# A change to a kernel

A Trainium2 kernel in raw Bass. Each change is traced through the code before it is run; then its result is given, and at the end why.

## The inputs

From the reference program:

~~~python
D_MODEL = 1024
BATCH = 1
SEQ = 256
DEPTH = 2
HEAD_DIM = 64
N_HEADS_TOTAL = D_MODEL // HEAD_DIM
N_HEADS_A = N_HEADS_TOTAL // 4
N_HEADS_B = N_HEADS_TOTAL // 4
N_HEADS_C = N_HEADS_TOTAL // 2
N_KV_C = N_HEADS_C // 4
N_IDX_HEADS = 4
IDX_DIM = HEAD_DIM
TOPK_MAX = 256
WINDOW = 128
BLOCK = 128
ROPE_THETA = 10000.0
NORM_EPS = 1e-6
MIX_WIDTH = N_HEADS_TOTAL * HEAD_DIM
D_FF = -(-8 * D_MODEL // (3 * 256)) * 256
_COLS = (N_HEADS_A * HEAD_DIM, HEAD_DIM, HEAD_DIM,
         N_IDX_HEADS * IDX_DIM, IDX_DIM, N_IDX_HEADS,
         N_HEADS_B * HEAD_DIM, N_HEADS_B * HEAD_DIM, N_HEADS_B * HEAD_DIM,
         N_HEADS_C * HEAD_DIM, N_KV_C * HEAD_DIM, N_KV_C * HEAD_DIM)
IN_COLS = sum(_COLS)
CTX_LEN = 256
GRID_W = 64
EPS = 1e-6
A_HEADS = 4
A_QK = 128
A_V = 256
A_WIDTH = A_HEADS * A_V
A_CHUNK = 64
F_BIAS_LO = 3.0
F_BIAS_HI = 6.0
B_HEADS = 8
B_QK = 64
B_V = 128
B_WIDTH = B_HEADS * B_V
B_QBLOCK = 128
ROPE_AXIS_DIM = B_QK // 2
C_GROUPS = 4
N_BRANCH = 3
def setup_inputs(seed=0):
    out = dict(first_inputs(seed))
    for name, value in second_inputs(seed + 1).items():
        if name != "x":
            out[name + "_2"] = value
    return out
def setup_inputs(seed=0):
    import zlib
    import numpy as np
    out = dict(_drawn_inputs(seed))
    spreads = {}
    factors = {'ln1': 3.11,
     'ln2': 6.24,
     'qn_a': 8.0,
     'kn_a': 8.0,
     'qn_c': 8.0,
     'kn_c': 8.0,
     'sinks': 8.0,
     'g_out': 5.735,
     'norm_w_2': 8.0,
     'b_ada_2': 3.649,
     'a_norm_w_2': 8.0,
     'q_norm_w_2': 8.0,
     'k_norm_w_2': 8.0,
     'lambda_q1_2': 8.0,
     'lambda_k1_2': 8.0,
     'lambda_q2_2': 6.339,
     'lambda_k2_2': 8.0,
     'subln_w_2': 8.0}
    for name, (base, spread) in spreads.items():
        noise = np.random.default_rng([zlib.crc32(name.encode()), seed]).standard_normal(out[name].shape)
        drawn = base * np.exp(spread * noise) if base else spread * noise
        out[name] = jnp.asarray(drawn.astype(out[name].dtype))
    for name, factor in factors.items():
        out[name] = (out[name] * factor).astype(out[name].dtype)
    return out
~~~

## The kernel

This version passes the check below. Parts that the changes do not touch are left out, as marked.

~~~python
import numpy as np
import concourse.bass as bass
from concourse import mybir
from contextlib import ExitStack
P = 128
T = 256
D = 1024
KC = D // P
DEPTH = 2
D_FF = 2816
FC = D_FF // P
BEGUN = 1
# ... lines 13 to 18 left out
V_UNITS, QK_UNITS, WO_UNITS, FF_UNITS, DOWN_UNITS = 4, 16, KC, 2 * FC, 3 * KC
# ... lines 20 to 62 left out
CONST, COMMON_W = _places([("ident", P), ("ones", P), ("heads", P)])
FIRST_CONST, FIRST_W = _places([("rot", P), ("cos", T), ("sin", T), ("causal", 2 * T), ("strict", 2 * T),
                                ("band", 2 * T)])
SECOND_CONST, SECOND_W = _places([("axrot", P), ("axcos", T), ("axsin", T), ("lower", P), ("upper", P),
# ... lines 67 to 73 left out
def constants():
    f = np.float32
    first, second = np.zeros((P, COMMON_W + FIRST_W), f), np.zeros((P, COMMON_W + SECOND_W), f)
# ... lines 77 to 120 left out
def build(nc, stream, mods, consts, consts2, par1, par2, lam, ccols, xT, ctxT, outT):
# ... lines 122 to 130 left out
    XX = sb("XX", [P, KC, 2 * T])
    with nc.sbuf_tensor("ARF", [P, 16416], f32) as ARF:
        pass
    AR = sb("AR", [P, 16416], f32r)
    WH = sb("WH", [P, 4, KC, P], f32r)
    WL = sb("WL", [P, 4, KC, P], f32r)
# ... lines 137 to 144 left out
    M2 = sb("M2", [P, DEPTH, MOD2, 2])
    A2 = sb("A2", [P, DEPTH, KC, 2])
    COL = sb("COL", [P, 64])
    EPSC = sb("EPSC", [P, 2])
    UC = sb("UC", [P, 8, 4])
    LM = sb("LM", [P, 2 * DEPTH + 2 * DEPTH])
    LR = sb("LR", [P, 2, DEPTH])
    BC = sb("BC", [P, 2, 8])
    QN = sb("QN", [P, 3, 64])
    QV2 = M1[:, :, :].rearrange("p a b -> p (a b)")[:, 0:64]
    OC = P1[:, :, :].rearrange("p a b -> p (a b)")[:, 0:16 * KC].rearrange("p (i a b) -> p i a b", i=4, a=KC)
# ... lines 156 to 160 left out
    ident, ones, heads = const("ident"), const("ones"), const("heads")
# ... lines 162 to 195 left out
    SQ = work(7168, KC, T)
# ... lines 197 to 201 left out
    QRS, QV = work(22336, 2, 3, 4), work(22360, 2, 3, 4)
    TOP = work(22384, 2, 8)
    H2 = AR[:, 0:8192].rearrange("p (s k t) -> p s k t", s=2, k=KC)
# ... lines 205 to 209 left out
    SQ2 = work(12288, KC, 2 * T)
# ... lines 211 to 226 left out
    NX2, RS2 = work(16384, KC, 2 * T), work(20480, 2, 2 * T)
# ... lines 228 to 237 left out
    PS = ctx.enter_context(nc.psum_tensor("PS", [P, 8, 512], f32))
# ... lines 239 to 243 left out
    unit_done = sem("unit_done")
# ... lines 245 to 248 left out
    mod_used, group_read, mods_ready = (sem(n) for n in ("mod_used", "group_read", "mods_ready"))
    dve_chain, act_chain = sem("dve_chain"), sem("act_chain")
    cexp, cact = sem("cexp"), sem("cact")
    sq_done, sum_done, rstd_done = sem("sq_done"), sem("sum_done"), sem("rstd_done")
    sq_added, ctx_sq, ctx_added = sem("sq_added"), sem("ctx_sq"), sem("ctx_added")
    nx_done, nhi_done, norm_done = sem("nx_done"), sem("nhi_done"), sem("norm_done")
# ... lines 255 to 295 left out
    def earlier(u):
        layer = (FIRST_UNITS - DOWN_UNITS + KC) // 4
# ... lines 298 to 321 left out
    def looped(eng, base, count, step, body):
        with eng.Fori(0, count // step) as i:
            for j in range(step):
                body(i, j)
# ... lines 326 to 362 left out
        parts, last = unit_cuts(l), 8 * per_head(l) - 1
# ... lines 364 to 384 left out
    def score_runs(d, l):
        runs = []
        for (c, a), n in cells(d, l).items():
            at = score_at(c, a, l)
            if runs and runs[-1][1] + runs[-1][2] * P == at:
                runs[-1][2] += 1
            else:
# ... lines 392 to 416 stand in the diff
                else:
                    feature_unit(b, i, j, moving, n)
            for j in range(2, 8):
                qk(0, j)
            token_pair(st["av"], 0, 0, H2, 0, 4)
            pe.wait_ge(gdve, l + 1)
# ... lines 423 to 429 left out
            for j in (2, 4, 6):
                token_pair(st["av"], 0, j, H2, 0, 4)
# ... lines 432 to 440 left out
            def head_scores(h):
                if h:
                    pe.wait_ge(weighted, 8 * l + 2 * h)
                for c in range(4):
                    a = max(2 * l, 2 * (c // 2))
                    at = score_at(c, a, l)
                    out, keys = FLAT[:, at:at + (4 - a) * P], slice(c * P, (c + 1) * P)
# ... lines 448 to 469 left out
            def gate_unit(x):
# ... lines 471 to 473 left out
                feature_unit(u, 0, 0, moving, n, bank=7 if x % 2 else 3)
# ... lines 475 to 493 left out
            feature_unit(st["amerge"], 0, 0, moving, n)
# ... lines 495 to 505 left out
            def merge(b, branch, count=16):
                def pair(i, j):
                    if j % 2:
                        feature_unit(b, i, j, ymoving, n, (y_done, (3 * l + branch) * KC))
                    else:
                        feature_unit(b, i, j, moving, n)
                looped(pe, b, count, 4, pair)
            b = st["amerge"]
            for j in range(1, 4):
                if j % 2:
                    feature_unit(b, 0, j, ymoving, n, (y_done, 3 * l * KC))
                else:
                    feature_unit(b, 0, j, moving, n)
# ... lines 519 to 543 left out
            for x in range(8):
                feature_unit(st["bq"], 0, x, moving, n)
# ... lines 546 to 548 left out
            for x in range(8):
                feature_unit(st["bk"], 0, x, all_moving, 2 * T)
# ... lines 551 to 566 left out
            def score(f):
# ... lines 568 to 571 left out
                for m in range(2):
                    rows = slice(64 * m, 64 * m + 64)
# ... lines 574 to 594 left out
            def piece(x, begin, end):
# ... lines 596 to 602 left out
                for k in range(begin, end):
                    pe.matmul(out, WH[:, u % 4, k, :], moving[:, 0, k, :], start=(k == 0), stop=False)
                    pe.matmul(out, WH[:, u % 4, k, :], moving[:, 1, k, :], start=False, stop=False)
                    last = pe.matmul(out, WL[:, u % 4, k, :], moving[:, 0, k, :], start=False, stop=(k == KC - 1))
                if end == KC:
                    last.then_inc(unit_done, 1)
# ... lines 609 to 634 left out
            for x in range(4):
                token_pair(st["cu"], 0, 2 * x, H2, 2 * l, 4)
# ... lines 637 to 664 left out
            looped(pe, st["cz"], 8, 4, lambda i, j: feature_unit(st["cz"], i, j, moving, n))
            merge(st["cmerge"], 2)
            looped(pe, st["out"], 8, 4, lambda i, j: feature_unit(st["out"], i, j, moving, n, (a_done, l * KC)))
# ... lines 668 to 687 left out
                if x >= 2:
                    cosine(l, 8 + x - 2)
            cosine(l, 14)
            cosine(l, 15)
            first = st["bv"] + 4
        lows(first, total)
# ... lines 694 to 706 stand in the diff
                last.then_inc(nhi_done, 1)
            def copied(b, dst, lo, scale=1.0):
                def body(i, j):
                    done(b, i, j)
                    bank = (b + j) % 4
                    act.activation(dst[:, bass.ds(4 * i + j, 1), lo:], PS[:, bank:bank + 1, 0:2 * T - lo],
# ... lines 713 to 734 left out
            u = st["ag"]
            done(u, 0, 0)
            act.activation(GT, PS[:, u % 4, :], ACT.Identity,
                           bias=P2[:, l, PAR2["bif"]:PAR2["bif"] + 1]).then_inc(bank_read[u % 4], 1)
# ... lines 739 to 751 left out
            act.activation(CF[0:4, :, :], CF[0:4, :, :], ACT.Ln, bias=EPSC[0:4, 1:2]).then_inc(gprep, 1)
# ... lines 753 to 778 left out
            def decays(e):
# ... lines 780 to 785 left out
                for c in range(4):
                    bias = UC[:, 4 * d + c, h:h + 1]
                    if c >= 2 * l:
                        last = act.activation(EBF[:, d, at[c, c], :], NMD[:, d, c * P:(c + 1) * P], ACT.Exp, bias=bias)
                    for y, z in beyond(d, c, l):
                        last = act.activation(EBF[:, d, at[c, y]:at[c, y] + z - y, :].rearrange("p a b -> p (a b)"),
                                              NMS[:, d, y * P:z * P], ACT.Exp, bias=bias)
                last.then_inc(decayed, 1)
            def high(e):
                d, cut = e % 2, slice(0, len(cells(e % 2, l)))
# ... lines 796 to 806 left out
            def squares(h):
# ... lines 808 to 810 left out
                for a in range(2 * l, 4):
                    ins = act.activation(WASTE[:, a, :], HT[:, h, a, :], ACT.Square, accum_out=MSQ[:, h, a:a + 1])
# ... lines 813 to 849 left out
            def merge(name, branch, last=None):
# ... lines 851 to 861 left out
                looped(act, b, 12, 4, body)
# ... lines 863 to 870 left out
            def projected(b, x, dst, lo, gain, place):
# ... lines 872 to 876 left out
                act.activation(SQB[:, x % 2, lo:], PS[:, bank, 0:2 * T - lo], ACT.Square).then_inc(bank_read[bank], 1)
# ... lines 878 to 902 left out
            def exps(f):
# ... lines 904 to 908 left out
                for m in range(2):
                    at = 16 * q + 2 * h + m
                    sums = BC[:, f % 2, 5:6] if m else OC[:, 0, h, q:q + 1]
                    last = act.activation(PB[:, f % 2, m, 0:keys], PS[:, 2 * (f % 2) + m, 0:keys], ACT.Exp,
                                          bias=BC[:, f % 2, 2 + m:3 + m], scale=QN[:, 1, at:at + 1], accum_out=sums)
# ... lines 914 to 917 left out
            def head_squares(h):
                if h >= 2:
                    act.wait_ge(sum2, 8 * l + h - 1)
                act.activation(SQH[:, h % 2, t0:], PS[:, 6 + h % 2, t0:], ACT.Square).then_inc(sq2, 1)
# ... lines 922 to 977 left out
            def acc_high(k):
                act.wait_ge(acc_done, (2 * l + 1) * KC + k + 1 + BEGUN)
                act.activation(H2[:, 0, k, t0:], ACC[:, k, t0:], ACT.Copy).then_inc(ahi, 1)
# ... lines 981 to 986 left out
            else:
                for k in range(KC):
                    if k < KC - 1:
                        next_high(st["out"], 0, k)
                    evicted(act, st["out"] + k)
                    squared(XX[:, k, :], SQ2[:, k, :])
                next_high(st["out"], 0, KC - 1)
        for l in range(DEPTH):
            layer(l)
# ... lines 996 to 1019 stand in the diff
            chain(dve.tensor_scalar(CMX[0:64, :, :], NX2[0:64, 0:2, :], 0.0, None, ALU.mult))
            chain(dve.tensor_copy(VH[:, :, :, T:T + 2], ones[:, 0:32].rearrange("p (b h c) -> p b h c", b=4, h=4)))
            chain(dve.tensor_tensor(PICK, ident[:, 0:4], ident[:, 32:36], ALU.add))
            def scan_forward(dst, src, other, op):
                chain.wait()
                chain(dve.tensor_tensor_scan(dst[0:4, 0, :], src[0:4, 0, :], other(slice(0, 2 * T), 0), 0.0, op, op))
            def scan_back(dst, src, other, op):
                chain(dve.tensor_tensor_scan(dst[0:4, 1, 0:T][:, ::-1], src[0:4, 1, 0:T][:, ::-1],
                                             other(slice(0, T), 1)[:, ::-1], 0.0, op, op))
                chain.wait()
                chain(dve.tensor_tensor_scan(dst[0:4, 1, T:][:, ::-1], src[0:4, 1, T:][:, ::-1],
                                             other(slice(T, 2 * T), 1)[:, ::-1], dst[0:4, 1, 0:1], op, op))
            none, same = (lambda cut, d: TG[0:4, d, cut]), (lambda cut, d: GI[0:4, d, cut])
            def gates(x):
                if x == 1:
                    dve.wait_ge(gprep, l + 1)
                    chain.wait()
                    chain(dve.scalar_tensor_tensor(GF[0:4, :, :], GF[0:4, :, :], 0.0, CF[0:4, :, :], ALU.min,
                                                   ALU.subtract))
# ... lines 1039 to 1041 left out
                if x == 3:
                    chain.wait()
                    chain(dve.tensor_tensor(GI[0:4, :, :], GI[0:4, :, :], CF[0:4, :, :], ALU.subtract))
# ... lines 1045 to 1053 left out
            for x in range(8):
                lo, scale = (0, float(P) ** -0.5) if x % 2 else (t0, 1.0)
                dve.wait_ge(qk_hi, 8 * l + x + 1)
                dve.scalar_tensor_tensor(QKL[:, x, lo:], PS[:, (b + x) % 4, 0:2 * T - lo], scale,
                                         QKH[:, x, lo:].bitcast(f32), ALU.mult,
                                         ALU.subtract).then_inc(bank_read[(b + x) % 4], 1)
# ... lines 1060 to 1062 left out
            for x in range(8):
                row = x % 2 * 2
                dve.wait_ge(v_hi, 8 * l + x + 1)
                dve.tensor_tensor(VL[:, row:row + 2, x // 2, :], PS[:, (b + x) % 4, :].rearrange("p (b c) -> p b c", b=2),
                                  VH[:, row:row + 2, x // 2, 0:T].bitcast(f32),
                                  ALU.subtract).then_inc(bank_read[(b + x) % 4], 1)
                next_low(b, 0, x)
                if x == 1:
                    dve.wait_ge(cm_hi, l + 1)
                    dve.tensor_tensor(CMX[32:36, :, :], CM[0:4, :, :], CMX[0:4, :, :].bitcast(f32),
                                      ALU.subtract).then_inc(cm_done, 1)
# ... lines 1074 to 1085 left out
            def weigh(e):
# ... lines 1087 to 1089 left out
                for at, score, blocks in score_runs(d, l):
                    cut = slice(at * P, (at + blocks) * P)
                    ins = dve.tensor_tensor(flat[:, cut], flat[:, cut], FLAT[:, score:score + blocks * P], ALU.mult)
                ins.then_inc(weighted, 1)
            def low_part(e):
                d, cut = e % 2, slice(0, len(cells(e % 2, l)))
                dve.wait_ge(ehi, 8 * l + e + 1)
                dve.tensor_tensor(EBL[:, d, cut, :], EBF[:, d, cut, :], EBH[:, d, cut, :].bitcast(f32),
                                  ALU.subtract).then_inc(elo, 1)
            def post(e, first):
                d, h, past = e % 2, e // 2, pairs_past(e, first, l)
                sums = PS[:, pair_bank(e, first, l):pair_bank(e, first, l) + 2, :]
                den, r = sums[:, :, T], DEN[:, first:first + 2]
# ... lines 1103 to 1109 left out
                if d == 0:
                    dve.tensor_tensor(HT[:, h, first:first + 2, :], sums[:, :, 0:T],
# ... lines 1112 to 1114 left out
                for a in range(2):
                    ins = dve.scalar_tensor_tensor(HT[:, h, first + a, :], sums[:, a, 0:T], r[:, a:a + 1],
# ... lines 1117 to 1154 left out
            def y_low(k):
                dve.wait_ge(yhi, 24 * l + k + 1)
                dve.tensor_tensor(Y2[:, 1, k, t0:], G[:, k, t0:], Y2[:, 0, k, t0:].bitcast(f32),
                                  ALU.subtract).then_inc(y_done, 1)
# ... lines 1159 to 1172 left out
            def z_gate(name, branch):
                b = st[name]
                def body(i, j):
# ... lines 1176 to 1185 left out
                    dve.tensor_tensor(Y2[:, 1, bass.ds(4 * i + j, 1), t0:], yb,
                                      Y2[:, 0, bass.ds(4 * i + j, 1), t0:].bitcast(f32), ALU.subtract).then_inc(y_done, 1)
# ... lines 1188 to 1283 left out
            def folded(j):
                b = st["cu"]
                if l == 0 or j % 2:
                    x = j if l == 0 else j - 1
                    row, cut = (j % 2 * 2 if l == 0 else 2), slice(j // 2 * 2 * P, (j // 2 + 1) * 2 * P)
# ... lines 1289 to 1293 left out
                    ins = dve.tensor_tensor(V2[:, row + 1, cut], PS[:, (b + x) % 4, 0:T], FOLD[:, j % 4, :],
                                            ALU.subtract)
# ... lines 1296 to 1317 left out
            sums, total_of, spread, var = (OC[:, i, :, 2 * l:] for i in (1, 0, 2, 3))
            chain(dve.scalar_tensor_tensor(spread, total_of, EPS, total_of, ALU.mult, ALU.mult))
            chain.wait()
            dve.scalar_tensor_tensor(var, sums, 1.0 / P, spread, ALU.mult, ALU.add).then_inc(var2, 1)
# ... lines 1322 to 1328 left out
            def b_low(k):
                dve.wait_ge(yhi, 24 * l + 8 + k + 1)
                dve.tensor_tensor(Y2[:, 1, k, t0:], YB[:, k, t0:], Y2[:, 0, k, t0:].bitcast(f32),
                                  ALU.subtract).then_inc(y_done, 1)
# ... lines 1333 to 1346 left out
            for i, (p, y) in enumerate(items):
                dve.wait_ge(f_copied, copied + i + 1)
                first, second = (x.rearrange("p (e c b) -> p c e b", e=2, c=2)
                                 for x in (PS[:, 4 + i % 4, 0:T], FOLD[:, i % 4, :]))
                for o, op in enumerate((ALU.add, ALU.subtract)):
                    out = KB[:, 2 * y + o, p * T:(p + 1) * T].rearrange("p (c e b) -> p c e b", c=2, e=2)
                    ins = dve.tensor_tensor(out, first, second, op)
# ... lines 1354 to 1356 left out
            for i, (p, y) in enumerate(items):
# ... lines 1358 to 1367 left out
                dve.tensor_tensor(until, cosines, sines, ALU.subtract).then_inc(f2_read, 1)
            dve.wait_ge(f2_read, past + len(items))
            z_gate("cz", 2)
            def acc_low(k):
                dve.wait_ge(ahi, l * KC + k + 1)
                dve.tensor_tensor(H2[:, 1, k, t0:], ACC[:, k, t0:], H2[:, 0, k, t0:].bitcast(f32),
                                  ALU.subtract).then_inc(a_done, 1)
            merge("cmerge", 2, acc_low)
            b = st["out"]
            def residual(i, j, squares=False):
                bank, k = (b + j) % 4, 4 * i + j
                if squares and k >= 2:
                    squares_added(idx + 1, k - 1, SQ2[:, 0, :], SQ2[:, k - 1, :])
                done(b, i, j)
                for p in parts(l):
                    x = XX[:, bass.ds(4 * i + j, 1), p * T:(p + 1) * T]
                    ins = dve.scalar_tensor_tensor(x, PS[:, bank:bank + 1, p * T - t0:(p + 1) * T - t0],
                                                   M2[:, l, bass.ds(4 * i + (16 + j), 1), 1 - p], x, ALU.mult, ALU.add)
                ins.then_inc(bank_read[bank], 1)
                next_low(b, i, j)
            if l == DEPTH - 1:
                for i in range(2):
# ... lines 1390 to 1405 left out
    def _(sp):
# ... lines 1407 to 1422 left out
        def unit(v, i=0):
            for half in range(2):
# ... lines 1425 to 1428 left out
                cut = slice(half * KC // 2, (half + 1) * KC // 2)
                sp.dma_start(raw(v, half), stream[4 * i + v, :, cut, :]).then_inc(raw_signal(v, half), 16)
        def units(first, end):
# ... lines 1432 to 1460 left out
        for l in range(DEPTH):
            for v in range(PER):
# ... lines 1463 to 1472 left out
                if l == DEPTH - 1 and v == IN_UNITS + WO_UNITS + 24:
                    sp.wait_ge(turned, 8 * DEPTH)
                    sp.dma_start(XX[:, :, 0:T], ctxT).then_inc(later_in, 16)
# ... lines 1476 to 1478 left out
        units(u, total)
        finish(sp)
    @block.gpsimd
    def _(pool):
# ... lines 1483 to 1495 left out
        cut = slice(KC // 2, KC)
        def low(u, i=0):
            pool.wait_ge(hi_done, 8 * i + (2 * u + 2))
            pool.tensor_tensor(WL[:, u % 4, cut, :], raw(u, 1),
                               WH[:, u % 4, cut, :].bitcast(f32), ALU.subtract).then_inc(lo_done[1], 1)
# ... lines 1501 to 1508 left out
        def hidden(l, first):
            with pool.Fori(0, FF_UNITS // 4) as i:
                for j in range(4):
                    low(first + j, i)
                    if j % 2:
                        pool.wait_ge(ffhi, 2 * i + (l * FC + j // 2 + 1))
                        chunk = bass.ds(2 * i + j // 2, 1)
                        pool.tensor_tensor(HID[:, 1, chunk, :], GATE[:, 2:3, :], HID[:, 0, chunk, :].bitcast(f32),
                                           ALU.subtract).then_inc(ff_done, 1)
# ... lines 1518 to 1534 left out
    def _(pe):
# ... lines 1536 to 1557 left out
        def unit_wait(base, i, j):
            u = base + j
            for half in range(2):
                pe.wait_ge(lo_done[half], 4 * i + (u + 1))
            if u >= 4:
                pe.wait_ge(bank_read[u % 4], i + earlier(u))
            return u
        def feature_unit(base, i, j, moving, n, ready=None, bank=None):
            u = unit_wait(base, i, j)
            for k in range(KC):
# ... lines 1568 to 1570 left out
                pe.matmul(out, WH[:, u % 4, k, :], moving[:, 0, k, :], start=(k == 0), stop=False)
                pe.matmul(out, WH[:, u % 4, k, :], moving[:, 1, k, :], start=False, stop=False)
                last = pe.matmul(out, WL[:, u % 4, k, :], moving[:, 0, k, :], start=False, stop=(k == KC - 1))
            last.then_inc(unit_done, 1)
        def units_begun(group, index, between=None):
            for u, moving, n in group:
                unit_wait(u, 0, 0)
            for k in range(KC):
                pe.wait_ge(nhi_done, index * KC + k + 1)
                for u, moving, n in group:
                    out = PS[:, u % 4, 0:n]
                    pe.matmul(out, WH[:, u % 4, k, :], moving[:, 0, k, :], start=(k == 0), stop=False)
                    pe.matmul(out, WL[:, u % 4, k, :], moving[:, 0, k, :], start=False, stop=False)
            for x, (u, moving, n) in enumerate(group):
                for k in range(KC):
                    if x == 0:
                        pe.wait_ge(norm_done, index * KC + k + 1)
                    last = pe.matmul(PS[:, u % 4, 0:n], WH[:, u % 4, k, :], moving[:, 1, k, :], start=False,
                                     stop=(k == KC - 1))
# ... lines 1590 to 1595 stand in the diff
            for part in range(2):
                pe.wait_ge(lo_done[part], 4 * i + (u + 2))
            for x in (u, u + 1):
                if x >= 4:
                    pe.wait_ge(bank_read[x % 4], i + earlier(x))
            for b in blocks:
                at = (b % half) * 2 * P
                out = PS[:, (u + b // half) % 4, at:at + 2 * P].rearrange("p (a c) -> p a c", a=2)
                cut = slice((first + b) * P, (first + b + 1) * P)
                both = slice(u % 4, u % 4 + 2)
                for k in range(KC):
                    if ready is not None:
                        pe.wait_ge(ready[0], ready[1] + k + 1)
                    pe.matmul(out, still[:, 0, k, cut], WH[:, both, k, :], start=(k == 0), stop=False)
                    pe.matmul(out, still[:, 0, k, cut], WL[:, both, k, :], start=False, stop=False)
                    last = pe.matmul(out, still[:, 1, k, cut], WH[:, both, k, :], start=False,
                                     stop=(k == KC - 1))
            if end - first - 1 in blocks:
                last.then_inc(unit_done, 2)
        def down_unit(l, base, i, j):
            u, b = base + j, j // 3
            for half in range(2):
                pe.wait_ge(lo_done[half], 12 * i + (u + 1))
            if j % 3 == 0:
                pe.wait_ge(bank_read[b], i + earlier(base))
            for k in range(KC if j % 3 < 2 else FC - 2 * KC):
                kk = (j % 3) * KC + k
                pe.wait_ge(ff_done, l * FC + kk + 1 + BEGUN)
                pe.matmul(PS[:, b, 0:T], WH[:, u % 4, k, :], HID[:, 0, kk, :], start=(kk == 0), stop=False)
                pe.matmul(PS[:, b, 0:T], WH[:, u % 4, k, :], HID[:, 1, kk, :], start=False, stop=False)
# ... lines 1626 to 1632 stand in the diff
            def norm_sums(half):
                index = 2 * l + half
                pe.wait_ge(common_in, 32)
                if index:
                    pe.wait_ge(sq_added, index)
                    pe.matmul(PS[:, 6, 0:T], ones, SQ[:, 0, :], start=True, stop=False)
                for k in range(KC - 1 if index else 0, KC):
                    pe.wait_ge(sq_done, index * KC + k + 1)
                    last = pe.matmul(PS[:, 6, 0:T], ones, SQ[:, k, :], start=(k == 0), stop=(k == KC - 1))
                last.then_inc(sum_done, 1)
# ... lines 1643 to 1652 left out
            def unit(x):
                feature_unit(base, 0, x, H1, T)
            def key_sums(c):
# ... lines 1656 to 1661 left out
                cut = slice(2, 3) if c else slice(0, 2)
# ... lines 1663 to 1687 left out
            def index_scores(n):
# ... lines 1689 to 1691 left out
                for p, h in enumerate(PLACE):
                    r = slice(64 * (h % 2), 64 * (h % 2) + 64)
# ... lines 1694 to 1697 left out
            for x in range(IN_UNITS):
                if x in (VALUES, VALUES + 2):
                    token_pair(base, 0, x, H1, 0, 2)
                elif x == 0:
                    units_begun([(base + y, H1, T) for y in range(BEGINNING[l])], 2 * l)
# ... lines 1703 to 1726 left out
            def score(i):
# ... lines 1728 to 1748 left out
                for p, h in enumerate(PLACE):
                    r = slice(64 * (h % 2), 64 * (h % 2) + 64)
# ... lines 1751 to 1809 left out
            looped(pe, b, WO_UNITS, 4, lambda i, j: feature_unit(b, i, j, OS, T, (olo, l * KC)))
# ... lines 1811 to 1820 left out
            for j in range(2 * FF_STEPS):
                if j == 0:
                    units_begun([(b2 + y, H1, T) for y in range(3)], 2 * l + 1)
                elif j > 2:
                    feature_unit(b2, 0, j, H1, T)
                if l and j % 2 and j // 2 < FF_STEPS - NORM_STEPS:
                    modulate(at + j // 2)
            b4 = b2 + 2 * FF_STEPS
# ... lines 1829 to 1835 stand in the diff
        for l in range(DEPTH):
            second(l)
    @block.scalar
    def _(act):
        chain = Chain(act, act_chain)
        def split_high(u, i, rounds):
            for half in range(2):
                cut = slice(half * KC // 2, (half + 1) * KC // 2)
                raw_wait(act, u, half, 4 * rounds * i)
                act.activation(WH[:, u % 4, cut, :], raw(u, half), ACT.Copy).then_inc(hi_done, 1)
        def high_half(u, half):
            cut = slice(half * KC // 2, (half + 1) * KC // 2)
            raw_wait(act, u, half)
            act.activation(WH[:, u % 4, cut, :], raw(u, half), ACT.Copy).then_inc(hi_done, 1)
        def next_high(base, i, j, rounds=1):
            act.wait_ge(unit_done, 4 * rounds * i + (base + j + 1))
# ... lines 1852 to 1854 left out
        def done(base, i, j, rounds=1):
            act.wait_ge(unit_done, 4 * rounds * i + (base + j + 1))
# ... lines 1857 to 1862 left out
        def inverse_root(y, v, sums, scale, read, done, square=None):
            ins = act.activation(v, sums, ACT.Identity, bias=EPSC[:, 0:1], scale=scale)
# ... lines 1865 to 1874 left out
            else:
                chain(act.activation(y, y, ACT.Exp, scale=-0.5))
                chain.wait()
                act.activation(square, y, ACT.Square).then_inc(done, 1)
        def root(y, sums, scale, done):
            chain(act.activation(y, sums, ACT.Ln, bias=EPSC[:, 0:1], scale=scale))
            chain.wait()
            act.activation(y, y, ACT.Exp, scale=-0.5).then_inc(done, 1)
        def squared(x, dst):
            act.activation(dst, x, ACT.Square).then_inc(sq_done, 1)
        def norm(l, half):
# ... lines 1886 to 1888 left out
            act.wait_ge(sum_done, 2 * l + half + 1)
            root(RS[:, 1, :], PS[:, 6, 0:T], 1.0 / D, rstd_done)
# ... lines 1891 to 1893 left out
            for k in range(KC):
                act.wait_ge(nx_done, (2 * l + half) * KC + k + 1)
                at = 24 * half + k
                act.activation(H1[:, 0, k, :], NX[:, k, :], ACT.Identity,
                               bias=M1[:, l, at:at + 1]).then_inc(nhi_done, 1)
# ... lines 1899 to 1901 left out
        def first_layer(l):
            base = l * PER
            norm(l, 0)
            def key_roots(c):
                cut, n = slice(2, 3) if c else slice(0, 2), 2 - c
# ... lines 1907 to 1910 left out
            for x in range(IN_UNITS):
# ... lines 1912 to 1916 left out
                elif x in GAIN_OF:
# ... lines 1918 to 1923 left out
                    act.activation(squares, PS[:, bank, 0:T], ACT.Square).then_inc(bank_read[bank], 1)
# ... lines 1925 to 1934 left out
            def exps(name, n):
# ... lines 1936 to 1942 left out
                for p in range(4):
                    last = act.activation(PR[:, n, p, 0:w], banks(n)[:, p, 0:w], ACT.Exp,
                                          bias=COL[:, c + 4 + p:c + 5 + p], scale=QRS[:, n, g, p:p + 1],
                                          accum_out=COL[:, c + 8 + p:c + 9 + p])
                last.then_inc(exped, 1)
            def stick_logs(n):
# ... lines 1949 to 1954 left out
                act.activation(dst, dst, ACT.Ln, bias=EPSC[:, 1:2]).then_inc(bl, 1)
# ... lines 1956 to 1971 left out
            def heads_out(i):
# ... lines 1973 to 1978 left out
                act.activation(SQO[i % 4], PS[:, 6, 0:T], ACT.Square).then_inc(o_read, 1)
# ... lines 1980 to 2035 left out
            looped(act, b2, FF_UNITS, 4, hidden)
            exponentials()
            b3 = b2 + FF_UNITS
            if l == DEPTH - 1:
                act.wait_ge(lam_r, 1)
                act.activation(LM[:, 0:4], LR[:, :, :].rearrange("p a b -> p (a b)"), ACT.Exp).then_inc(lam_e, 1)
                act.wait_ge(later_in, 16 * 3)
            for j in range(DOWN_UNITS):
# ... lines 2044 to 2051 stand in the diff
            next_high(b3, 0, DOWN_UNITS - 1)
        exponentials()
        act.wait_ge(c_in, 16)
        act.activation(CT[:, 0, :, :], CC[:, :, :], ACT.Exp, scale=-1.0).then_inc(cexp, 1)
        act.wait_ge(cexp, 2)
        act.wait_ge(x_in, 16)
        for l in range(DEPTH):
            first_layer(l)
        second_act(act, done, next_high, high_half, exponentials, sigmoids, gate_functions, inverse_root, chain, root, squared)
    @block.vector
    def _(dve):
        chain = Chain(dve, dve_chain)
        def split_low(u, i, rounds):
            dve.wait_ge(hi_done, 8 * rounds * i + (2 * u + 1))
            cut = slice(0, KC // 2)
            dve.tensor_tensor(WL[:, u % 4, cut, :], raw(u, 0), WH[:, u % 4, cut, :].bitcast(f32),
                              ALU.subtract).then_inc(lo_done[0], 1)
# ... lines 2069 to 2072 left out
        def done(base, i, j, rounds=1):
            dve.wait_ge(unit_done, 4 * rounds * i + (base + j + 1))
# ... lines 2075 to 2084 left out
        def refined(y, t, sums, scale):
            chain(dve.scalar_tensor_tensor(t, sums, EPS / scale, y, ALU.add, ALU.mult))
            chain.wait()
            chain(dve.scalar_tensor_tensor(t, t, -0.5 * scale, y, ALU.mult, ALU.mult))
            chain.wait()
            chain(dve.scalar_tensor_tensor(y, t, 1.5, y, ALU.add, ALU.mult))
            chain.wait()
        def squares_added(index, k, first, other):
            dve.wait_ge(sq_done, index * KC + k + 1)
            if k > 1:
                chain.wait()
            ins = dve.tensor_tensor(first, first, other, ALU.add)
            if k == KC - 2:
                ins.then_inc(sq_added, 1)
            else:
                chain(ins)
        def norm(l, half):
            dve.wait_ge(rstd_done, 2 * l + half + 1)
            refined(RS[:, 1, :], RS[:, 0, :], PS[:, 6, 0:T], 1.0 / D)
# ... lines 2104 to 2108 left out
            def low(k):
                dve.wait_ge(nhi_done, (2 * l + half) * KC + k + 1)
                at = 24 * half + k
                dve.scalar_tensor_tensor(H1[:, 1, k, :], NX[:, k, :], M1[:, l, at:at + 1],
                                         H1[:, 0, k, :].bitcast(f32), ALU.add, ALU.subtract).then_inc(norm_done, 1)
            for k in range(KC):
                dve.scalar_tensor_tensor(NX[:, k, :], X[:, k, :], A1[:, l, half, k:k + 1], RS[:, 1, :],
                                         ALU.mult, ALU.mult).then_inc(nx_done, 1)
# ... lines 2117 to 2120 left out
        def extract(g):
# ... lines 2122 to 2124 left out
            if g >= FIRST_GROUPS:
                m2 = M2[:, :, :, :].rearrange("p l m c -> p (l m) c")
# ... lines 2127 to 2130 left out
            bias = PAR1["bmod"] + at
            chain(dve.tensor_tensor(M1[:, l, at:at + 16], MT[:, :, 0], P1[:, l, bias:bias + 16], ALU.add))
# ... lines 2133 to 2151 left out
        def modulated():
            dve.wait_ge(mod_read, BESIDE_HALVES)
            bias = PAR1["bmod"]
            chain(dve.tensor_tensor(M1[:, 1, :], M1[:, 1, :], P1[:, 1, bias:bias + MOD1], ALU.add))
            chain.wait()
            scales(1, 0, MOD1)
        def columns2():
            chain.wait()
            for c in range(2):
                ins = dve.tensor_tensor(M2[:, :, :, c], M2[:, :, :, c],
                                        P2[:, :, PAR2["bada"]:PAR2["bada"] + MOD2], ALU.add)
            ins.then_inc(mods_ready, 1)
            dve.wait_ge(mods_ready, 1)
            for c in range(2):
                chain(dve.scalar_tensor_tensor(A2[:, :, :, c], M2[:, :, KC:2 * KC, c], 1.0,
                                               P2[:, :, PAR2["norm"]:PAR2["norm"] + KC], ALU.add, ALU.mult))
            chain.wait()
        def lambdas():
# ... lines 2170 to 2174 left out
            chain(dve.tensor_tensor(LM[:, 4:6], LM[:, 2:4], LM[:, 0:2], ALU.subtract))
# ... lines 2176 to 2182 left out
        def first_layer(l):
# ... lines 2184 to 2273 left out
            def stick_sums(n):
# ... lines 2275 to 2284 left out
                dve.tensor_tensor(SM[:, n, :, 0:w], SM[:, n, :, 0:w], STK[:, :, 0:w], ALU.subtract).then_inc(bq, 1)
# ... lines 2286 to 2366 left out
            for half in range(2):
                for n in range(2):
                    cut = slice(8 * half, 8 * half + 8)
# ... lines 2370 to 2372 left out
            for k in range(KC):
                g = PAR1["gout"] + k
                dve.wait_ge(ohi, l * KC + k + 1)
                dve.scalar_tensor_tensor(OS[:, 1, k, :], PS[:, 1 + k % 6, 0:T], P1[:, l, g:g + 1],
                                         OS[:, 0, k, :].bitcast(f32), ALU.mult, ALU.subtract).then_inc(olo, 1)
            extract(group + 1)
            b = base + IN_UNITS
            for k in range(KC):
                if k >= 2:
                    squares_added(2 * l + 1, k - 1, SQ[:, 0, :], SQ[:, k - 1, :])
# ... lines 2383 to 2408 left out
            else:
                begun = 2 * (KC - NORM_STEPS)
                looped(dve, b2, begun, 4, lambda i, j: hidden(b2, i, j))
                extract(group + 2)
                b4 = b2 + begun
                looped(dve, b4, FF_UNITS - begun, 4, lambda i, j: hidden(b4, i, j))
            b3 = b2 + FF_UNITS
# ... lines 2416 to 2420 left out
            sums = SQ2[:, :, T:2 * T] if last else SQ
            for j in range(DOWN_UNITS):
                k, bank = j // 3, j // 3 % 4
                if j % 3 == 2:
                    if k >= 2:
                        squares_added(2 * l + 2, k - 1, sums[:, 0, :], sums[:, k - 1, :])
                    done(b3, 0, j)
                    dve.scalar_tensor_tensor(X[:, k, :], PS[:, bank, 0:T], M1[:, l, 40 + k:41 + k], X[:, k, :],
                                             ALU.mult, ALU.add).then_inc(bank_read[bank], 1)
                next_low(b3, 0, j)
                for n in () if l else behind(FF_UNITS + j):
# ... lines 2432 to 2446 stand in the diff
        dve.memset(EPSC[:, 1:2], 1.0).then_inc(cexp, 1)
        dve.wait_ge(cexp, 2)
        chain(dve.tensor_scalar(CT[:, 1, :, :], CT[:, 0, :, :], 1.0, None, ALU.add))
        chain.wait()
        chain(dve.reciprocal(CT[:, 0, :, :], CT[:, 1, :, :]))
        chain.wait()
        dve.tensor_tensor(CA[:, :, :], CC[:, :, :], CT[:, 0, :, :], ALU.mult).then_inc(cact, 1)
        dve.wait_ge(cact, 1)
        for c in range(2):
            cut = slice(c * STRIP // 2, (c + 1) * STRIP // 2)
# ... lines 2457 to 2459 left out
        second_dve(dve, done, next_low, refine, chain, refined, squares_added)
# ... lines 2461 to 2468 left out
def _weights(a):
# ... lines 2470 to 2477 left out
    for l in range(DEPTH):
# ... lines 2479 to 2485 left out
        both = np.stack([a["w_gate"][l].reshape(D, FC, P), a["w_up"][l].reshape(D, FC, P)], 2)
        put(both.reshape(D, 2 * D_FF))
# ... lines 2488 to 2493 left out
    for l in range(DEPTH):
        w = a["w_in_2"][l]
        cuts = np.cumsum([512, 512, 1024, 16, 1024, 1024, 1024, 1024, 1024, 1024, 1024, 1024])
        aq, ak, av, ag, ao, az, bq, bk, bv, bz, cu, cz, mg = np.split(w, cuts, axis=1)
        g = np.zeros((D, 2 * P), np.float32)
        for i in range(4):
            g[:, 32 * i:32 * i + 4] = ag[:, 4 * i:4 * i + 4]
        put(g)
        put(np.stack([aq.reshape(D, 4, P), ak.reshape(D, 4, P)], 2).reshape(D, D))
# ... lines 2503 to 2505 left out
        def pairs(i, out):
            m = mg[:, i * D:(i + 1) * D].reshape(D, KC, P)
            put(np.stack([m, out.reshape(D, KC, P)], 2).reshape(D, 2 * D))
# ... lines 2509 to 2514 left out
        at_pair = np.arange(D).reshape(4, P, 2).transpose(0, 2, 1).reshape(-1)
# ... lines 2516 to 2521 left out
def _modulations(a):
# ... lines 2523 to 2525 left out
    rows = np.ascontiguousarray(a["w_mod"][1].T).reshape(BESIDE * KC, 2, P, D).transpose(0, 2, 1, 3)
# ... lines 2527 to 2557 left out
def _laid_out(a):
    p1, p2, lam = _parameters(a)
    first, second = constants()
    cols = np.stack([_column(a["c"][0]), _column(a["c_2"][0]), _column(a["c_ctx_2"])], 1)
    chunked = lambda x: x.T.reshape(KC, P, T).transpose(1, 0, 2)
    return {"stream": _weights(a), "mods": _modulations(a), "consts": first, "consts2": second, "par1": p1, "par2": p2, "lam": lam,
            "ccols": cols, "xT": chunked(a["x"][0]), "ctxT": chunked(a["ctx_2"][0])}
def kernel(**inputs):
# ... lines 2566 to 2575 left out
    return r.results[0]["outT"].transpose(1, 0, 2).reshape(D, T).T[None]
~~~

## The check

Each version is built for the chip and then run in the instruction-level simulator with its race detector on. The run must end, and the outputs must be finite and agree with the reference within bounds. A version can fail by a data race, a semaphore race, a deadlock, NaN or inf, wrong values, a read of memory that it has not written, or a refusal by the build. The simulator fills memory that was never written with NaN and refuses most reads of bytes that still belong to an earlier tile. The race detector takes semaphore waits and drains, with what follows from them, as order. Queue order serves between TensorE's matmuls and transposes, except in the row-tile case below; on another engine it does not order a compute instruction's write after an earlier compute instruction's read, whatever the distance. It also counts as data races, when nothing orders them, two engines on one PSUM bank and 32-partition quadrant, reads included; two matmuls from different row tiles of one tiling mode into one bank and quadrant; and two Pool instructions in which different Q7 cores both read or both write the same 16 partitions, the cores being counted from each operand's start partition. A wait on an engine's compute instruction covers its earlier compute instructions. Most reads of SBUF or PSUM bytes last written under another tensor's name are refused, padding included.

## Change 1, to the kernel above

~~~diff
--- before.py
+++ after.py
@@ -392,25 +392,28 @@
                 runs.append([n, at, 1])
         return runs
     FLAT = PS[:, :, :].rearrange("p b n -> p (b n)")
-    def second_pe(pe, feature_unit, token_pair, units_begun):
+    def second_pe(pe, feature_unit, token_pair, units_begun, units_begun_by_halves):
         def layer(l):
             st, t0 = stages(l), l * T
             idx = 4 + l
             moving, all_moving, ymoving = H2[:, :, :, t0:], H2, Y2[:, :, :, t0:]
             n = 2 * T - t0
-            if l == 0:
-                pe.wait_ge(ctx_added, 1)
-            pe.wait_ge(sq_added, idx)
-            pe.matmul(PS[:, 6, :], ones, SQ2[:, 0, :], start=True, stop=False)
-            pe.wait_ge(sq_done, idx * KC + KC)
-            pe.matmul(PS[:, 6, :] if l else PS[:, 6, T:2 * T], ones, SQ2[:, KC - 1, :] if l else SQ2[:, KC - 1, T:2 * T],
-                      start=False, stop=True).then_inc(sum_done, 1)
+            def sums():
+                cut = slice(0, 2 * T) if l else slice(T, 2 * T)
+                pe.wait_ge(sq_added, idx)
+                pe.matmul(PS[:, 6, cut], ones, SQ2[:, 0, cut], start=True, stop=False)
+                pe.wait_ge(sq_done, idx * KC + KC)
+                pe.matmul(PS[:, 6, cut], ones, SQ2[:, KC - 1, cut], start=False, stop=True).then_inc(sum_done, 1)
             def filler():
                 for half in range(2):
                     pe.wait_ge(lo_done[half], st["ag"] + 2)
                 pe.matmul(PS[:, (st["ag"] + 1) % 4, 0:P], ident, ident, start=True, stop=True).then_inc(unit_done, 1)
             b = st["aqk"]
-            units_begun([(st["ag"], all_moving, 2 * T), (b, moving, n), (b + 1, all_moving, 2 * T)], idx, filler)
+            if l:
+                sums()
+                units_begun([(st["ag"], all_moving, 2 * T), (b, moving, n), (b + 1, all_moving, 2 * T)], idx + 1, filler)
+            else:
+                units_begun_by_halves((st["ag"], b, b + 1), idx, idx + 1, sums, filler)
             def qk(i, j):
                 if j % 2:
                     feature_unit(b, i, j, all_moving, 2 * T)
@@ -694,13 +697,13 @@
     def second_act(act, done, next_high, high_half, exponentials, sigmoids, gate_functions, inverse_root, chain, root, squared):
         def layer(l):
             st, t0 = stages(l), l * T
-            idx, n = 4 + l, 2 * T - l * T
+            idx, n = 5 + l, 2 * T - l * T
             act.wait_ge(sum_done, idx + 1)
-            root(RS2[:, 1, :], PS[:, 6, :], 1.0 / D, rstd_done)
-            act.wait_ge(mods_ready, 1)
+            fresh = slice(0, 2 * T) if l else slice(T, 2 * T)
+            root(RS2[:, 1, fresh], PS[:, 6, fresh], 1.0 / D, rstd_done)
             for k in range(KC):
                 act.wait_ge(nx_done, idx * KC + k + 1)
-                for c in range(2):
+                for c in range(1 + l):
                     cut = slice((1 - c) * T, (2 - c) * T)
                     last = act.activation(H2[:, 0, k, cut], NX2[:, k, cut], ACT.Identity,
                                           bias=M2[:, l, k, c:c + 1])
@@ -996,24 +999,30 @@
     def second_dve(dve, done, next_low, refine, chain, refined, squares_added):
         def layer(l):
             st, t0 = stages(l), l * T
-            idx, n = 4 + l, 2 * T - l * T
+            idx, n = 5 + l, 2 * T - l * T
             dve.wait_ge(rstd_done, idx + 1)
-            refined(RS2[:, 1, :], RS2[:, 0, :], PS[:, 6, :], 1.0 / D)
+            fresh = slice(0, 2 * T) if l else slice(T, 2 * T)
+            refined(RS2[:, 1, fresh], RS2[:, 0, fresh], PS[:, 6, fresh], 1.0 / D)
+            def low_of(k, c):
+                cut = slice((1 - c) * T, (2 - c) * T)
+                return dve.scalar_tensor_tensor(H2[:, 1, k, cut], NX2[:, k, cut], M2[:, l, k, c:c + 1],
+                                                H2[:, 0, k, cut].bitcast(f32), ALU.add, ALU.subtract)
             def low(k):
                 dve.wait_ge(nhi_done, idx * KC + k + 1)
-                for c in range(2):
-                    cut = slice((1 - c) * T, (2 - c) * T)
-                    ins = dve.scalar_tensor_tensor(H2[:, 1, k, cut], NX2[:, k, cut], M2[:, l, k, c:c + 1],
-                                                   H2[:, 0, k, cut].bitcast(f32), ALU.add, ALU.subtract)
+                for c in range(1 + l):
+                    ins = low_of(k, c)
                 ins.then_inc(norm_done, 1)
             for k in range(KC):
-                for c in range(2):
+                for c in range(1 + l):
                     cut = slice((1 - c) * T, (2 - c) * T)
                     ins = dve.scalar_tensor_tensor(NX2[:, k, cut], XX[:, k, cut], A2[:, l, k, c:c + 1],
                                                    RS2[:, 1, cut], ALU.mult, ALU.mult)
                 ins.then_inc(nx_done, 1)
             for k in range(KC):
                 low(k)
+            if l == 0:
+                for k in range(KC):
+                    low_of(k, 1).then_inc(norm_done, 1)
             next_low(st["ag"], 0, 0)
             next_low(st["ag"], 0, 1)
             chain(dve.memset(TG[0:4, :, :], 0.0))
@@ -1590,6 +1599,36 @@
                 last.then_inc(unit_done, 1)
                 if x == 0 and between is not None:
                     between()
+        def units_begun_by_halves(units, early_at, late_at, sums, between):
+            early, late = slice(0, T), slice(T, 2 * T)
+            for u in units:
+                unit_wait(u, 0, 0)
+            for k in range(KC):
+                pe.wait_ge(nhi_done, early_at * KC + k + 1)
+                for u in units:
+                    pe.matmul(PS[:, u % 4, early], WH[:, u % 4, k, :], H2[:, 0, k, early], start=(k == 0), stop=False)
+                    pe.matmul(PS[:, u % 4, early], WL[:, u % 4, k, :], H2[:, 0, k, early], start=False, stop=False)
+                if k == 1:
+                    sums()
+            for k in range(KC):
+                pe.wait_ge(nhi_done, late_at * KC + k + 1)
+                for u in units:
+                    pe.matmul(PS[:, u % 4, late], WH[:, u % 4, k, :], H2[:, 0, k, late], start=False, stop=False)
+                    pe.matmul(PS[:, u % 4, late], WL[:, u % 4, k, :], H2[:, 0, k, late], start=False, stop=False)
+            for u in units:
+                for k in range(KC):
+                    if u == units[0]:
+                        pe.wait_ge(norm_done, early_at * KC + k + 1)
+                    pe.matmul(PS[:, u % 4, late], WH[:, u % 4, k, :], H2[:, 1, k, late], start=False, stop=False)
+            for u in units:
+                for k in range(KC):
+                    if u == units[0]:
+                        pe.wait_ge(norm_done, late_at * KC + k + 1)
+                    last = pe.matmul(PS[:, u % 4, early], WH[:, u % 4, k, :], H2[:, 1, k, early], start=False,
+                                     stop=(k == KC - 1))
+                last.then_inc(unit_done, 1)
+                if u == units[0]:
+                    between()
         def token_pair(base, i, j, still, first, end, ready=None, only=None):
             u, half = base + j, (end - first) // 2
             blocks = range(end - first) if only is None else [only]
@@ -1626,7 +1665,7 @@
                 last = pe.matmul(PS[:, b, 0:T], WL[:, u % 4, k, :], HID[:, 0, kk, :], start=False,
                                  stop=(kk == FC - 1))
             last.then_inc(unit_done, 1)
-        second = second_pe(pe, feature_unit, token_pair, units_begun)
+        second = second_pe(pe, feature_unit, token_pair, units_begun, units_begun_by_halves)
         def first_layer(l):
             base = l * PER
             at = LEAD + l * LAYER_STEPS[0]
@@ -1829,7 +1868,14 @@
             looped(pe, b4, FF_UNITS - 2 * FF_STEPS, 4,
                    lambda i, j: feature_unit(b4, i, j, H1, T))
             b3 = b2 + FF_UNITS
-            looped(pe, b3, DOWN_UNITS, 12, lambda i, j: down_unit(l, b3, i, j))
+            if l < DEPTH - 1:
+                looped(pe, b3, DOWN_UNITS, 12, lambda i, j: down_unit(l, b3, i, j))
+            else:
+                for j in range(DOWN_UNITS):
+                    down_unit(l, b3, j // 12, j % 12)
+                    if j == 10:
+                        pe.wait_ge(ctx_added, 1)
+                        pe.matmul(PS[:, 5, 0:T], ones, SQ2[:, 0, 0:T], start=True, stop=True).then_inc(sum_done, 1)
         pe.wait_ge(cact, 1)
         for l in range(DEPTH):
             first_layer(l)
@@ -2044,8 +2090,17 @@
                 k = j // 3
                 if j < DOWN_UNITS - 1:
                     next_high(b3, 0, j)
-                if j % 3 == 0 and l == DEPTH - 1:
-                    act.activation(SQ2[:, k, 0:T], XX[:, k, 0:T], ACT.Square).then_inc(ctx_sq, 1)
+                if l == DEPTH - 1:
+                    if j < KC:
+                        act.activation(SQ2[:, j, 0:T], XX[:, j, 0:T], ACT.Square).then_inc(ctx_sq, 1)
+                    if j == 11:
+                        act.wait_ge(sum_done, 2 * DEPTH + 1)
+                        root(RS2[:, 1, 0:T], PS[:, 5, 0:T], 1.0 / D, rstd_done)
+                        act.wait_ge(mods_ready, 1)
+                    if 15 <= j < 15 + KC:
+                        act.wait_ge(nx_done, 2 * DEPTH * KC + j - 14)
+                        act.activation(H2[:, 0, j - 15, 0:T], NX2[:, j - 15, 0:T], ACT.Identity,
+                                       bias=M2[:, 0, j - 15, 1:2]).then_inc(nhi_done, 1)
                 if j % 3 == 2:
                     act.wait_ge(bank_read[k % 4], earlier(b3) + k // 4 + 1)
                     squared(X[:, k, :], SQ2[:, k, T:2 * T] if l == DEPTH - 1 else SQ[:, k, :])
@@ -2432,15 +2487,21 @@
                     modulate(n)
                 if l == 0 and FF_UNITS + j == BESIDE_AT[-1] + 1:
                     modulated()
-                if last and j % 3 == 0 and k:
-                    dve.wait_ge(ctx_sq, k + 1)
-                    if k > 1:
+                if last and 0 < j < KC:
+                    dve.wait_ge(ctx_sq, j + 1)
+                    if j > 1:
                         chain.wait()
-                    ins = dve.tensor_tensor(SQ2[:, 0, 0:T], SQ2[:, 0, 0:T], SQ2[:, k, 0:T], ALU.add)
-                    if k == KC - 1:
+                    ins = dve.tensor_tensor(SQ2[:, 0, 0:T], SQ2[:, 0, 0:T], SQ2[:, j, 0:T], ALU.add)
+                    if j == KC - 1:
                         ins.then_inc(ctx_added, 1)
                     else:
                         chain(ins)
+                if last and j == 12:
+                    dve.wait_ge(rstd_done, 2 * DEPTH + 1)
+                    refined(RS2[:, 1, 0:T], RS2[:, 0, 0:T], PS[:, 5, 0:T], 1.0 / D)
+                if last and 13 <= j < 13 + KC:
+                    dve.scalar_tensor_tensor(NX2[:, j - 13, 0:T], XX[:, j - 13, 0:T], A2[:, 0, j - 13, 1:2],
+                                             RS2[:, 1, 0:T], ALU.mult, ALU.mult).then_inc(nx_done, 1)
         for at, signal in enumerate((ff_done, gated, acc_done)):
             dve.memset(COL[:, 56 + at:57 + at], 0.0).then_inc(signal, BEGUN)
         chain(dve.memset(EPSC[:, 0:1], EPS))
~~~

### Trace

1. Inventory.
- `second_pe`: takes `units_begun_by_halves`; the sums move into `sums()`, over PSUM bank 6. Layer 0 runs by halves with indices 4 and 5; layer 1 passes `idx + 1` = 6.
- `second_act`: `idx` goes from `4 + l` to `5 + l`; `root` runs on the `fresh` columns; the `mods_ready` wait leaves; layer 0 makes only c = 0.
- `second_dve`: `idx` goes from `4 + l` to `5 + l`; NX2, H2 and `norm_done` are split by half.
- New PE function over banks u % 4, reading H2 and waiting on `nhi_done` and `norm_done`.
- PE down stage of first layer 1: unrolled, with a ones-matmul into bank 5 and a `sum_done` increment at j = 10.
- ACT down stage: context squares at j = 0..7, root at j = 11, H2 high halves at j = 15..22.
- DVE down stage: context sums at j = 1..7, `refined` at j = 12, NX2 at j = 13..20.

2. `sum_done` and `rstd_done`. The four norms of the first layers give 4. The new matmul gives the fifth, and ACT waits `2 * DEPTH + 1` = 5. Layer 0's `sums()` gives the sixth; ACT waits `idx + 1` = 6 with idx = 5. Layer 1 gives 7 and waits 7. `rstd_done` takes 5, 6, 7 the same way. These counts agree.

3. `nx_done` and `nhi_done`. The first layers leave 32 in each. DVE's early NX2 writes bring `nx_done` to 33..40 at j = 13..20. ACT at j = 15 waits 32 + 1 = 33, at j = 22 waits 40. `nhi_done` reaches 40, and PE waits `4 * 8 + k + 1` = 33..40 for the early half. The late half is 41..48, which index 5 matches. Layer 1 uses 49..56 at index 6.

4. `norm_done`. DVE issues the eight late-half lows first, giving 33..40, then the eight context lows, giving 41..48. PE waits `early_at * KC + k + 1` = 33..40 before reading `H2[:, 1, k, late]`, and 41..48 before `H2[:, 1, k, early]`. The crossed names agree with DVE's order.

5. Does the late half, with `start=False` throughout, add onto stale PSUM data? `start=(k == 0)` on the early half clears the written bits over the whole 2 KiB bank. The Trainium skill's PSUM page gives that as the zero region, so the late columns are overwritten first and then accumulate. Each u has its own bank (three consecutive units modulo 4), and `sums()` is in bank 6, so no clearing crosses groups.

6. Down-stage progress in first layer 1. ACT's squares at j = 0..7 follow its `later_in` wait for 48. DVE's add at j = 7 waits `ctx_sq` ≥ 8, which ACT gives at its own j = 7. `ctx_added` then rises and PE passes at j = 10. ACT waits 5 on `sum_done` at j = 11, DVE waits 5 on `rstd_done` at j = 12. No wait here looks ahead. XX reads on DVE follow `ctx_sq`, which follows ACT's wait on the load.

7. Early writes of `H2[:, 0, j - 15, 0:T]` fall within AR columns 0..4095 while PE still reads HID. The places of H1 and HID are on left-out lines, and so are bank 5's other users. Neither can be settled from the print. `mods_ready` is still waited on before M2 is read, at j = 11.

8. Who else uses the renumbered `idx`? In `second_dve`, `idx` also appears in `residual`, which the diff does not touch: `squares_added(idx + 1, k - 1, SQ2[:, 0, :], SQ2[:, k - 1, :])`. That function waits `dve.wait_ge(sq_done, index * KC + k + 1)`. The question is whether `sq_done` was shifted as well.

9. `sq_done` by count. Context squares increment `ctx_sq`, not `sq_done`, so the new early norm adds nothing to it. The norms at index 0..3 take 8 each, 32. First layer 1's down stage calls `squared(...)` eight times, reaching 40, which `squares_added(2 * l + 2, ...)` reads as index 4. PE agrees: `idx = 4 + l` is kept there, and `sums()` waits `idx * KC + KC` = 40 for layer 0. In second layer 0, ACT's output stage calls `squared(XX[:, k, :], SQ2[:, k, :])` for k = 0..7, giving 41..48. PE's layer 1 waits 5 * 8 + 8 = 48.

10. DVE in second layer 0, by hand. Before the change idx = 4, so at k = 2 it called `squares_added(5, 1, ...)` and waited 5 * 8 + 1 + 1 = 42, the square of k = 1. After it, idx = 5: `squares_added(6, 1, ...)` waits 6 * 8 + 1 + 1 = 50. At k = 7 the value would be 6 * 8 + 6 + 1 = 55, where 47 was meant.

11. Is the `squares` branch taken in layer 0? The call is among left-out lines. PE's layer 1 waits `sq_added` ≥ 5, though. Indices 1, 2, 3 and 4 account for four increments, and the only printed source of the fifth is this helper reached from layer 0's `residual`. ACT's `else` branch squares XX for that same norm, so the branch is needed.

12. Can `sq_done` reach 50 by another route? In order, DVE stops in `residual` at k = 2 before its eviction of that bank. ACT's `evicted(act, st["out"] + k)` precedes `squared` for k; its body is not printed, but even if ACT ran all eight squares the count ends at 48. More squares could only come in ACT's layer 1, which starts with `act.wait_ge(sum_done, 7)`. That increment comes from PE's layer 1 `sums()`, behind `pe.wait_ge(sq_added, 5)`, and that comes from the stopped DVE at k - 1 = 6. The ring is closed: DVE on `sq_done`, ACT on `sum_done`, PE on `sq_added`.

13. Weighing. The by-halves accumulation, the crossed `norm_done` counts and the early norm's counters hold. The region of H2 and bank 5 stay open but show no printed fault. The stale `idx + 1` in `residual` waits for 50 on a semaphore that stops at 48 or earlier, on every schedule. The forecast is a run that gets through the first layers, stops in the output stage of second layer 0 and never ends.

Verdict before the run: it deadlocks (chance of passing: 3 in 100).

### Result

The version deadlocked.

~~~text
DeadlockException: Deadlock detected!
simulate(): machine quiescent with 11 timeline(s) still parked — deadlock:
  Core 0: ACT waits for DVE, DVE waits for ACT.
  The program has branches, so an instruction said to be still to come may never run.
  Core 0: ACT is stuck at I-17696 (Activation, kernel.py:1930): bank_read0 (Sem114) is 73 and must be >= 74. DVE I-22264 (TensorScalarPtr, kernel.py:1393) would add 1, but comes 2 instructions after I-22261, where DVE is stuck; 26 more instructions would add to it.
  Core 0: DVE is stuck at I-22261 (TensorTensor, kernel.py:2151): sq_done (Sem141) is 42 and must be >= 50. ACT I-17696 (Activation, kernel.py:1930) would add 1, but ACT is stuck at it; 5 more instructions would add to it.
  Core 0: PL is stuck at I-1653 (TensorTensor, kernel.py:1508): hi_done (Sem110) is 658 and must be >= 660. ACT I-17699 (Activation, kernel.py:1891) would add 1, but comes 2 instructions after I-17696, where ACT is stuck; 205 more instructions would add to
~~~

## Trying a fix

Steps 8, 10 and 12 found it: DVE's wait for `sq_done` ≥ 50, with 42 reached, is `residual`'s `idx + 1` after the renumbering. ACT's `bank_read0` wait (73, needs 74) follows from stopped DVE. `squares_added` needs index 5, now plain `idx`; `sq_done` itself is numbered correctly.

~~~diff
--- before.py
+++ after.py
@@ -1387,5 +1387,5 @@
                 bank, k = (b + j) % 4, 4 * i + j
                 if squares and k >= 2:
-                    squares_added(idx + 1, k - 1, SQ2[:, 0, :], SQ2[:, k - 1, :])
+                    squares_added(idx, k - 1, SQ2[:, 0, :], SQ2[:, k - 1, :])
                 done(b, i, j)
                 for p in parts(l):
~~~

With `idx` = 5 the wait at k = 2 is 42, already reached, and at k = 7 it is 47 of 48. The fifth `sq_added` then lets PE's layer 1 go on, and its later indices already agree. The first layers and the early norm ran to this point without a reported race. What remains open is a left-out use of `idx` or wrong values that the deadlock hid, so passing is likely. Chance of passing: 88 in 100.

The patched version passed the check.

The run confirms the count: the patched version ends, agrees with the reference and shows no race in the simulator; it was not run on a chip. The patch cures the fault. It adds no wait and gives up nothing of the change: the early context norm and the start by halves stay. The printed code shows no other `squares_added` call that needs mending. That no left-out line misuses `idx` is supported by the pass, not read from the print.

## Why change 1 failed

The rule is the code's own count: an index passed to `squares_added` has to number rounds of `sq_done`, and the early context norm adds none, since its squares increment `ctx_sq`. Before the change `idx` was `4 + l` for every one of these semaphores, so `idx + 1` named the next round correctly. A chip would hang too, since the hangs page of the Trainium skill lists unsatisfiable semaphore waits as a cause.

The trace in hindsight. The forecast was right, and steps 8 to 10 decided it. Step 12 is false in "ACT on `sum_done`, PE on `sq_added`" as the closed ring: ACT is stuck earlier, on `bank_read0`, and the reported cycle is ACT with DVE. Step 5 is false in "three consecutive units modulo 4": `filler` takes `ag` + 1, and `put(g)` adds two units, so the units are `ag`, `ag` + 2 and `ag` + 3; their banks still differ. Step 7 is false in putting bank 5's other users on left-out lines only: the printed `PS[:, 1 + k % 6, 0:T]` in the first layers reads that bank at k = 4. For the rest, steps 7 and 11 rested on left-out lines. The failing run confirms the branch that step 11 inferred. The patched version, which keeps the rest of change 1, settles step 7's doubts about H2 and bank 5 for the simulator only.

To carry over. When a change shifts a shared round index because some semaphores gain a round, list every use of that index and recount each semaphore it reaches, since one that gained no round, like `sq_done` here, must keep its old value.
